# A change to a kernel

A Trainium2 kernel in raw Bass. Each change is traced through the code before it is run; then its result is given, and at the end why.

## The inputs

From the reference program:

~~~python
D_MODEL = 1024
BATCH = 1
SEQ = 512
DEPTH = 1
MIX_WIDTH = D_MODEL
CONV_WIDTH = MIX_WIDTH // 2
CONV_GROUPS = 8
CONV_K = 3
RET_WIDTH = MIX_WIDTH - CONV_WIDTH
RET_HEADS = 4
RET_HEAD_DIM = RET_WIDTH // RET_HEADS
RET_CHUNK = 128
ROPE_BASE = 10000.0
D_FF = 4 * D_MODEL
NORM_EPS = 1e-6
IN_COLS = 3 * CONV_WIDTH + 4 * RET_WIDTH
HEAD_DIM = 64
N_FOX_HEADS = 8
N_DSA_HEADS = 8
N_IDX_HEADS = 4
IDX_DIM = 64
TOPK_MAX = 256
Q_BLOCK = 128
N_BUCKETS = 32
MAX_DISTANCE = 128
D_FF_2 = 4 * D_MODEL
EPS = 1e-6
FOX_W = N_FOX_HEADS * HEAD_DIM
DSA_W = N_DSA_HEADS * HEAD_DIM
SPLIT_SIZES = [
    FOX_W, FOX_W, FOX_W,
    N_FOX_HEADS,
    DSA_W, DSA_W, DSA_W,
    N_IDX_HEADS * IDX_DIM,
    IDX_DIM,
    N_IDX_HEADS,
    D_MODEL, D_MODEL,
]
D_IN = int(sum(SPLIT_SIZES))
SPLIT_POINTS = [int(v) for v in np.cumsum(SPLIT_SIZES)[:-1]]
_drawn_inputs = setup_inputs
def setup_inputs(seed=0):
    out = dict(first_inputs(seed))
    for name, value in second_inputs(seed + 1).items():
        if name != "x":
            out[name + "_2"] = value
    return out
def setup_inputs(seed=0):
    import zlib
    import numpy as np
    out = dict(_drawn_inputs(seed))
    spreads = {}
    factors = {'ret_norm_g': 2.887,
     'g_norm1_2': 5.156,
     'b_forget_2': 7.234,
     'g_norm2_2': 3.928,
     'g_final_2': 2.906}
    for name, (base, spread) in spreads.items():
        noise = np.random.default_rng([zlib.crc32(name.encode()), seed]).standard_normal(out[name].shape)
        drawn = base * np.exp(spread * noise) if base else spread * noise
        out[name] = __import__('jax').numpy.asarray(drawn.astype(out[name].dtype))
    for name, factor in factors.items():
        out[name] = (out[name] * factor).astype(out[name].dtype)
    return out
~~~

## The kernel

This version passes the check below. Parts that the changes do not touch are left out, as marked.

~~~python
from contextlib import ExitStack
import concourse.bass as bass
import numpy as np
from concourse import mybir
F32 = mybir.dt.float32
F32R = mybir.dt.float32r
BF16 = mybir.dt.bfloat16
ALU = mybir.AluOpType
ACT = mybir.ActivationFunctionType
P = 128
T = 512
NT = T // P
D = 1024
KC = D // P
QW = D // 2
NQ = QW // P
DFF = 4 * D
NF = DFF // D
HEADS = 8
HD = 64
IDX_HEADS = 4
# ... lines 22 to 25 left out
BUCKETS = 32
NREL = T + P
MASKED = -3.0e38
TAKEN = -3.4e38
SA, SB, TR, OU = 4, 5, 6, 7
# ... lines 31 to 34 left out
VECS = [("norm1_g", KC), ("conv_w", 3 * NQ), ("conv_norm_g", NQ), ("ret_norm_g", NQ), ("norm2_g", KC),
# ... lines 36 to 42 left out
NVEC = _n
NORMS = ["n1", "n2", "n3", "n4", "n5"]
# ... lines 45 to 47 left out
TAT = {}
# ... lines 49 to 53 left out
SMALL = TAT["sel8"]
def tables():
# ... lines 56 to 63 left out
    n = np.maximum(T - 1 - np.arange(NREL), 0)
    large = 16 + (np.log(np.maximum(n, 1) / 16.0) / np.log(8.0) * 16).astype(np.int64)
    bucket = np.where(n < 16, n, np.minimum(large, BUCKETS - 1))
    t[:BUCKETS, TAT["onehot"]:][:, :NREL] = bucket[None, :] == np.arange(BUCKETS)[:, None]
# ... lines 68 to 72 left out
    for h in range(NQ):
        gamma = 1.0 - 2.0 ** (-5.0 - h)
        diff = np.arange(T)[None, :] - r[:, None]
        t[:, TAT["decay"] + h * T:][:, :T] = np.where(diff >= 0, gamma ** np.maximum(diff, 0), 0.0) * P ** -0.5
# ... lines 77 to 84 stand in the diff
    if not isinstance(n, int) or n > 0:
        eng.wait_ge(sem, n)
class Stage:
    def __init__(self, before, n, k, dmas=()):
        self.base = [b + (before.n if before and s < before.k else 0)
                     for s, b in enumerate(before.base if before else [1] * SLOTS)]
        self.raws = [b + (16 * before.n * before.dmas[s] if before and s < before.k else 0)
                     for s, b in enumerate(before.raws if before else [0] * SLOTS)]
        self.n, self.k = n, k
        self.dmas = list(dmas) or [1] * SLOTS
# ... lines 95 to 98 left out
def build(nc, tab, x, norm1_g, w_in, conv_w, conv_norm_g, ret_norm_g, w_out, norm2_g, w_up, w_down,
# ... lines 100 to 107 left out
    st_out = Stage(st_conv, KC // 4, 4)
# ... lines 109 to 112 left out
    st_out2 = Stage(st_bra, KC // 4, 4)
# ... lines 114 to 116 left out
    with ctx:
        def sb(name, shape, dt=F32, where=ctx):
            return where.enter_context(nc.sbuf_tensor(name, shape, dt))
        sems = {}
        def sem(name):
            if name not in sems:
                sems[name] = ctx.enter_context(nc.semaphore(name))
            return sems[name]
        xres = sb("xres", [P, KC, T])
        u_hi, u_lo = sb("u_hi", [P, KC, T], F32R), sb("u_lo", [P, KC, T], F32R)
        y_hi, y_lo = sb("y_hi", [P, KC, T], F32R), sb("y_lo", [P, KC, T], F32R)
        raw = sb("raw", [P, SLOTS, KC * P])
        w_hi, w_lo = sb("w_hi", [P, SLOTS, KC * P], F32R), sb("w_lo", [P, SLOTS, KC * P], F32R)
        small = sb("small", [P, SMALL])
        ident = small[:, TAT["ident"]:TAT["ident"] + P]
        group64 = small[:, TAT["group64"]:TAT["group64"] + P]
        flip8 = small[:, TAT["flip8"]:TAT["flip8"] + P]
        identb, causalb = sb("identb", [P, P], BF16), sb("causalb", [P, P], BF16)
        ones = sb("ones", [P, P])
        epsc = sb("epsc", [P, 1])
        vec = sb("vec", [P, NVEC])
# ... lines 138 to 143 stand in the diff
        top8 = sb("top8", [P, 8])
        nt = sb("nt", [P, 3, T])
        nsq = sb("nsq", [P, 2, T])
        nrs = sb("nrs", [P, T])
# ... lines 148 to 150 left out
        xtok = sb("xtok", [P, NT, D], where=start)
        start.close()
        acc = sb("acc", [P, 6 * D], where=one)
# ... lines 154 to 166 left out
        vrow = sb("vrow", [NVEC, P], where=pre)
        oneh = sb("oneh", [BUCKETS, NREL], where=pre)
        rbias = sb("rbias", [BUCKETS, HEADS], where=pre)
        fbrow = sb("fbrow", [HEADS, NREL], where=pre)
# ... lines 171 to 175 left out
        m_hi, m_lo = sb("m_hi", [P, KC, T], F32R, where=two), sb("m_lo", [P, KC, T], F32R, where=two)
# ... lines 177 to 180 left out
        index = ExitStack()
# ... lines 182 to 188 left out
        last = ExitStack()
        otok = sb("otok", [P, 2, D], where=last)
        last.close()
        ps = ctx.enter_context(nc.psum_tensor("ps", [P, 8, T], F32))
# ... lines 193 to 199 left out
        def _(sp):
            def load(st, s, i, *pairs):
                if st.raws[s] == 0:
                    sp.wait_ge(sem("x_in0"), 16)
                else:
                    sp.wait_ge(raw_ready[s], st.raws[s])
                wait(sp, lo_ready[s], st.turn(s, i))
                dst = raw[:, s, :].rearrange("p (k m) -> p k m", k=KC)
                for cut, src in pairs:
                    sp.dma_start(cut(dst), src).then_inc(raw_ready[s], 16)
            def whole(dst):
                return dst
            def cols(w, at, n=P):
# ... lines 213 to 220 stand in the diff
            with sp.Fori(0, NQ) as j:
                for s, at in enumerate([W1_CC, W1_CH, W1_CB]):
                    load(st_conv, s, j, (whole, cols(w_in, at + j * P)))
            with sp.Fori(0, KC // 4) as i:
                for s in range(4):
                    load(st_out, s, i, (whole, cols(w_out, i * 4 * P + s * P)))
            def mlp(st, up, down, with_ada):
                with sp.Fori(0, NF) as q:
                    for d in range(2):
                        with sp.Fori(0, 2) as i:
                            for s in range(4):
                                if d == 0:
                                    src = cols(up, q * D + i * 4 * P + s * P)
# ... lines 234 to 238 left out
                                if with_ada and s % 2:
                                    b = s // 2
                                    sp.wait_ge(sem(f"ada_used{b}"), q * 4 + 2 * d + i + 1)
                                    sp.wait_ge(sem("mix_done"), 1)
# ... lines 243 to 253 left out
            sp.wait_ge(sem("ada_sum"), 1)
            sp.wait_ge(sem("brow_out"), 16)
            shifted = bass.AP(bias_rows.tensor, 0, [[1, P], [NREL, HEADS], [1, T]])
            sp.dma_start(ftab[:], shifted).then_inc(sem("shifted_in"), 16)
            sp.dma_start(sel8[:], tab[0:HEADS, TAT["sel8"]:TAT["sel8"] + HEADS * P]).then_inc(sem("sel8_in"), 16)
# ... lines 259 to 271 left out
            for i in range(NT):
                sp.wait_ge(sem("otok0"), i + 1)
                sp.wait_ge(sem("otok1"), i + 1)
                sp.dma_start(out[0, i * P:(i + 1) * P, :], otok[:, i % 2, :]).then_inc(sem(f"out{i % 2}"), 16)
            sp.wait_ge(sem("out0"), 32)
            sp.wait_ge(sem("out1"), 32)
        @block.gpsimd
        def _(pool):
            for s in range(SLOTS):
                pool.sem_inc(lo_ready[s], 1)
            pool.memset(ones[:], 1.0).then_inc(sem("const"), 1)
            pool.memset(epsc[:], EPS).then_inc(sem("const"), 1)
# ... lines 284 to 287 left out
            for st in (st_ret, st_conv, st_out, st_mlp, st_idx, st_att, st_bra, st_out2, st_mlp2):
# ... lines 289 to 291 left out
                else:
                    with pool.Fori(0, st.n) as i:
# ... lines 294 to 296 left out
        def _(pe):
            def unit(st, s, i, r_hi, r_lo, chunk_ready=None, part=(0, KC), cols=P, ks=range(KC), bank=None,
                     opens=True, closes=True):
                bank = s if bank is None else bank
                if opens:
# ... lines 302 to 308 stand in the diff
                    for w, r in ((w_hi, r_hi), (w_hi, r_lo), (w_lo, r_hi)):
                        last = pe.matmul(ps[0:cols, bank, :], w[:, s, c], r[:, k, :],
                                         start=(k == ks[0] and w is w_hi and r is r_hi),
                                         stop=(k == ks[-1] and w is w_lo))
# ... lines 313 to 349 stand in the diff
                last.then_inc(sem(dst_sem), 1)
            def ret_scores(p):
                pe.wait_ge(sem("qk_ready"), 2 * p + 2)
                for b in range(NT):
                    if b >= 2:
                        pe.wait_ge(sem("sdec_ready"), NT * p + b - 1)
                    pe.matmul(ps[:, SA + b % 2, 0:T - b * P], kf[:, b * P:(b + 1) * P], qf[:, b * P:T],
                              start=True, stop=True).then_inc(sem("ret_s"), 1)
            def ret_out(p):
                pe.wait_ge(sem("vtok_ready"), p + 1)
                for b in range(NT):
                    pe.wait_ge(sem("sdec_ready"), NT * p + b + 1)
                    last = pe.matmul(ps[:, OU, b * P:T], vtok[:, b, :], sdec[:, b, 0:T - b * P],
                                     start=(b == 0), stop=(b == NT - 1))
                last.then_inc(sem("ret_o"), 1)
            def ret_sum(p):
                pe.wait_ge(sem("osq_ready"), p + 1)
# ... lines 367 to 373 stand in the diff
                    unit(st_ret, 1, j, u_hi, u_lo)
                if p is not None:
                    ret_out(p)
                pe.wait_ge(sem("vf_ready"), j + 1)
                turn_v(vf, "vf_turned")
                unit(st_ret, 2, j, u_hi, u_lo)
                if p is not None:
                    ret_sum(p)
                unit(st_ret, 3, j, u_hi, u_lo)
# ... lines 383 to 385 left out
            with pe.Fori(1, NQ) as j:
                ret(j, j - 1)
            def conv_sum(p):
                pe.wait_ge(sem("csq_ready"), p + 1)
                pe.matmul(ps[:, SB, :], group64, nsq[:, 1, :], start=True, stop=True
                          ).then_inc(sem("conv_sum"), 1)
            unit(st_conv, 0, 0, u_hi, u_lo)
            ret_scores(NQ - 1)
            unit(st_conv, 1, 0, u_hi, u_lo)
            ret_out(NQ - 1)
            unit(st_conv, 2, 0, u_hi, u_lo)
            ret_sum(NQ - 1)
            with pe.Fori(1, NQ) as j:
                unit(st_conv, 0, j, u_hi, u_lo)
# ... lines 400 to 416 stand in the diff
                        two_units(st, q * 4 + i, u_hi, u_lo, lambda k: pe.wait_ge(sem("norm_u"), before(norm) + k + 1))
                        for s in range(2, 4):
                            unit(st, s, q * 4 + i, u_hi, u_lo)
                    with pe.Fori(0, 2) as i:
                        for s in range(4):
                            unit(st, s, q * 4 + 2 + i, y_hi, y_lo,
                                 (lambda k: pe.wait_ge(sem("mlp_h"), q * KC + (mlp_before(name) + k + 1))) if s == 0 else None)
            square_sum("n2")
            mlp(st_mlp, "mlp", "n2")
            pe.wait_ge(sem("acc_done"), 2 * NF * 4 + 1)
            for m in range(6 * KC):
                last = pe.matmul(ps[:, SB, m:m + 1], acc[:, m * P:(m + 1) * P], ones[:, 0:1], start=True, stop=True)
            last.then_inc(sem("ada_sum"), 1)
            square_sum("n3")
            ready = lambda k: pe.wait_ge(sem("norm_u"), before("n3") + k + 1)
# ... lines 432 to 442 left out
            for i in range(NT):
                last = pe.transpose(ps[:, TR, i * 64:i * 64 + 32 + IDX_HEADS], fw[0:32 + IDX_HEADS, i * P:(i + 1) * P],
                                    ident[0:32 + IDX_HEADS, 0:32 + IDX_HEADS])
            last.then_inc(sem("wi_turned"), 1)
            def idx_scores(n):
                i, h = n // IDX_HEADS + 1, n % IDX_HEADS
                if n == 0:
                    pe.wait_ge(sem("qi_ready"), 3)
                    pe.wait_ge(sem("btab_ready"), HEADS)
# ... lines 452 to 456 left out
            def s_step(p, n, dsa):
# ... lines 458 to 467 left out
                if dsa:
                    last = pe.matmul(ps[:, bank, 0:keys], identb[:], sel[:, i, 0:keys], start=False, stop=True)
                else:
                    last = pe.matmul(ps[:, bank, keys - P:keys], identb[:], causalb[:], start=False, stop=True)
                last.then_inc(sem("att_s"), 1)
            def t_step(p, n):
# ... lines 474 to 479 left out
                for j in range(i + 1):
                    last = pe.transpose(ps[:, TR, j * P:(j + 1) * P], prob[:, n % 2, j * P:(j + 1) * P], ident)
                last.then_inc(sem("att_t"), 1)
            def pv(p, hh):
# ... lines 484 to 487 left out
                for j in range(NT):
                    last = pe.matmul(ps[b:b + HD, OU, j * P:T], vatok[:, j, b:b + HD], probt[:, j, j * P:T],
                                     start=(j == 0), stop=(j == NT - 1))
                last.then_inc(sem("att_o"), 1)
# ... lines 492 to 511 left out
            def halves(st, g, n=3):
                def one_half(s, h):
                    return lambda: unit(st, s, g, u_hi, u_lo, part=(h * KC // 2, (h + 1) * KC // 2),
                                        opens=(h == 0), closes=(h == 1))
# ... lines 516 to 525 left out
            pe.wait_ge(sem("relu_ready"), NT * (NT - 1))
# ... lines 527 to 535 left out
            pe.wait_ge(sem("ftab_ready"), HEADS)
# ... lines 537 to 544 left out
            def branch(m):
                pe.wait_ge(lo_ready[2], st_bra.turn(2, m) + 1)
                wait(pe, bank_free[2], st_bra.turn(2, m))
                for b, k0 in ((2, 0), (SA, NQ)):
                    for k in range(k0, k0 + NQ):
                        pe.wait_ge(sem("att_y"), k + 1)
                        c = slice(k * P, (k + 1) * P)
                        for w, r in ((w_hi, y_hi), (w_hi, y_lo), (w_lo, y_hi)):
                            last = pe.matmul(ps[:, b, :], w[:, 2, c], r[:, k, :],
                                             start=(k == k0 and w is w_hi and r is y_hi),
                                             stop=(k == k0 + NQ - 1 and w is w_lo))
                last.then_inc(used[2], 1)
            att(st_bra, halves(st_bra, 0, 2), 2 * NQ - 1, True)
            branch(0)
            with pe.Fori(1, KC) as m:
# ... lines 560 to 566 stand in the diff
            for i in range(NT):
                for c in range(2):
                    n = 2 * i + c
                    if n >= 4:
                        pe.wait_ge(sem(f"otok{c}"), i - 1)
                    if n == 0:
                        pe.wait_ge(sem("norm_u"), before("n5") + KC)
                    for m in range(4):
                        last = pe.transpose(ps[:, 4 + n % 4, m * P:(m + 1) * P],
                                            xres[:, 4 * c + m, i * P:(i + 1) * P], ident)
                    last.then_inc(sem("o_turned"), 1)
        @block.scalar
        def _(act):
            def ahead(st, s, i):
                t = s + AHEAD
                if t >= st.k:
                    t, i = t - st.k, i + 1
                act.wait_ge(raw_ready[t], st.landed(t, i))
                wait(act, used[t], st.turn(t, i))
                act.activation(w_hi[:, t, :], raw[:, t, :], ACT.Copy).then_inc(hi_ready[t], 1)
# ... lines 587 to 593 stand in the diff
                if name == "n3":
                    act.wait_ge(sem("both_sums"), 2)
                    act.activation(nrs[:], nrs[:], ACT.Sqrt).then_inc(sem("norm_root"), 1)
                    act.activation(nsq[:, 0, :], ps[:, TR, :], ACT.Sqrt, bias=epsc[:, 0:1], scale=1.0 / D
# ... lines 598 to 604 stand in the diff
                        act.wait_ge(sem("norm_t"), before(name) + m + 1)
                        if shift is None:
                            act.activation(u_hi[:, m, :], nt[:, m % 3, :], ACT.Copy).then_inc(sem("norm_hi"), 1)
                        else:
                            act.activation(u_hi[:, m, :], nt[:, m % 3, :], ACT.Identity,
# ... lines 610 to 615 stand in the diff
                    src = src.rearrange("t (j p) -> (t j) p", p=P)
                elif name == "c_2":
                    src = src.rearrange("a (j p) -> (a j) p", p=P)
                else:
                    src = src.rearrange("(j p) -> j p", p=P)
                act.dma_start(vrow[VAT[name]:VAT[name] + n, :], src).then_inc(sem("vrow_in"), 16)
            act.dma_start(oneh[:], tab[0:BUCKETS, TAT["onehot"]:TAT["onehot"] + NREL]).then_inc(sem("bias_in"), 16)
            act.dma_start(rbias[:], rel_bias_2).then_inc(sem("bias_in"), 16)
# ... lines 624 to 645 stand in the diff
                wait(act, sem("vf_turned"), j)
                act.activation(vf[:], ps[:, 0, :], ACT.Copy).then_inc(bank_free[0], 1)
                act.wait_ge(bank_free[0], st_ret.turn(0, j) + 1)
                act.sem_inc(sem("vf_ready"), 1)
            def osq(p):
                act.wait_ge(sem("ret_o"), p + 1)
                act.activation(osb[:], ps[:, OU, :], ACT.Copy).then_inc(sem("osb_ready"), 1)
                act.activation(nsq[:, 0, :], ps[:, OU, :], ACT.Square).then_inc(sem("osq_ready"), 1)
            def ret_root(p):
                act.wait_ge(sem("ret_sum"), p + 1)
                act.activation(nrs[:], ps[:, SA, :], ACT.Sqrt, bias=epsc[:, 0:1], scale=1.0 / P
                               ).then_inc(sem("ret_root"), 1)
            def ret_hi(p):
                act.wait_ge(sem("ret_y"), p + 1)
                act.activation(y_hi[:, ds(NQ + p, 1), :], nt[:, 1:2, :], ACT.Copy).then_inc(sem("ret_hi"), 1)
# ... lines 661 to 680 left out
            def cc(j):
                act.wait_ge(used[0], st_conv.turn(0, j) + 1)
                wait(act, sem("prod_ready"), j)
                act.activation(ccs[:], ps[:, 0, :], ACT.Copy).then_inc(bank_free[0], 1)
            def csq(j):
                act.wait_ge(sem("ycv_done"), j + 1)
                wait(act, sem("conv_sum"), j)
                act.activation(nsq[:, 1, :], ycv[:], ACT.Square).then_inc(sem("csq_ready"), 1)
            def conv_root(p):
                act.wait_ge(sem("conv_sum"), p + 1)
                act.activation(sg[:], ps[:, SB, :], ACT.Sqrt, bias=epsc[:, 0:1], scale=1.0 / HD
                               ).then_inc(sem("conv_root"), 1)
            def conv_hi(p):
                act.wait_ge(sem("conv_t"), p + 1)
                act.activation(y_hi[:, ds(p, 1), :], nt[:, 0:1, :], ACT.Copy).then_inc(sem("conv_hi"), 1)
# ... lines 696 to 718 left out
            def mlp(st, name, next_norm):
                def up(q, i):
                    for s in range(4):
# ... lines 722 to 725 left out
                        act.activation(nsq[:, s % 2, :], ps[:, s, :], ACT.Relu).then_inc(bank_free[s], 1)
# ... lines 727 to 767 left out
            def relu(n):
# ... lines 769 to 774 left out
                act.activation(nsq[:, n % 2, 0:(i + 1) * P], ps[:, SA + n % 2, 0:(i + 1) * P], ACT.Relu,
                               scale=HD ** -0.5).then_inc(sem("relu_ready"), 1)
# ... lines 777 to 792 left out
            def exps(p, a):
                for n in (2 * a, 2 * a + 1):
                    keys = (n % NT + 1) * P
                    act.wait_ge(sem("att_logit"), 8 * p + n + 1)
                    act.activation(prob[:, n % 2, 0:keys], prob[:, n % 2, 0:keys], ACT.Exp, bias=mneg[:, n:n + 1],
                                   scale=-1.0, accum_out=rowsum[:, n:n + 1]).then_inc(sem("att_exp"), 1)
# ... lines 799 to 811 left out
            for h in range(HEADS):
                act.wait_ge(sem("ftab_s"), h + 1)
                if h == 0:
                    act.wait_ge(sem("btab_s"), HEADS)
                act.activation(ftab[:, h, :], ps[:, SA + h % 2, :], ACT.Copy).then_inc(sem("ftab_ready"), 1)
# ... lines 817 to 837 left out
            def gate(s, m):
                act.wait_ge(used[s], st_bra.turn(s, m) + 1)
                wait(act, sem("merged"), m)
                act.activation(nsq[:, s, :], ps[:, s, :], ACT.Sigmoid).then_inc(sem("gate_ready"), 1)
                act.wait_ge(sem("gate_ready"), 2 * m + s + 1)
                act.sem_inc(bank_free[s], 1)
            def m_round(m):
                act.wait_ge(sem("merged"), m + 1)
                act.activation(m_hi[:, ds(m, 1), :], nt[:, 2:3, :], ACT.Copy).then_inc(sem("m_hi"), 1)
# ... lines 847 to 871 left out
            norm("n5", split=False)
            for n in range(1, 2 * NT, 2):
# ... lines 874 to 877 left out
                act.activation(otok[:, i % 2, T:D], ps[:, 4 + n % 4, :], ACT.Copy).then_inc(sem("otok1"), 1)
        @block.vector
        def _(dve):
            def clear_total(name):
                dve.memset(nt[:, 2, :], 0.0).then_inc(sem("total"), 1)
                if name == "n3":
                    dve.memset(nt[:, 1, :], 0.0).then_inc(sem("total_f"), 1)
# ... lines 885 to 891 stand in the diff
                    dve.tensor_tensor(nt[:, 1, :], nt[:, 1, :], sq, ALU.add).then_inc(sem("total_f"), 1)
                    dve.scalar_tensor_tensor(nt[:, 2, :], sq, gsq[:, m:m + 1], nt[:, 2, :], ALU.mult, ALU.add
                                             ).then_inc(sem("total"), 1)
                else:
                    dve.tensor_tensor(nt[:, 2, :], nt[:, 2, :], sq, ALU.add).then_inc(sem("total"), 1)
            def norm(name, gain, dst=True, shift=None):
                if name == "n3":
                    dve.wait_ge(sem("sum_f"), 1)
                    dve.tensor_scalar(nrs[:], ps[:, TR, :], EPS / D, EPS * EPS, ALU.mult, ALU.add
                                      ).then_inc(sem("both_sums"), 1)
                    dve.wait_ge(sem("both_sums"), 1)
                    dve.wait_ge(sem("norm_sum"), NORMS.index(name) + 1)
                    dve.scalar_tensor_tensor(nrs[:], ps[:, SA, :], 1.0 / D, nrs[:], ALU.mult, ALU.add
                                             ).then_inc(sem("both_sums"), 1)
                dve.wait_ge(sem("norm_root"), NORMS.index(name) + 1)
                dve.reciprocal(nrs[:], nrs[:]).then_inc(sem("norm_rinv"), 1)
                dve.wait_ge(sem("norm_rinv"), NORMS.index(name) + 1)
                def lo(m):
                    dve.wait_ge(sem("norm_hi"), before(name) + m + 1)
                    if shift is None:
                        dve.tensor_tensor(u_lo[:, m, :], nt[:, m % 3, :], u_hi[:, m, :], ALU.subtract
                                          ).then_inc(sem("norm_u"), 1)
                    else:
                        dve.scalar_tensor_tensor(u_lo[:, m, :], nt[:, m % 3, :], ada[:, shift + m:shift + m + 1],
                                                 u_hi[:, m, :], ALU.add, ALU.subtract).then_inc(sem("norm_u"), 1)
                for m in range(KC):
                    if not dst:
                        dve.scalar_tensor_tensor(xres[:, m, :], xres[:, m, :], gain(m), nrs[:], ALU.mult, ALU.mult
                                                 ).then_inc(sem("norm_u"), 1)
                        continue
                    if m >= 3:
                        dve.wait_ge(sem("norm_u"), before(name) + m - 2)
                    dve.scalar_tensor_tensor(nt[:, m % 3, :], xres[:, m, :], gain(m), nrs[:], ALU.mult, ALU.mult
                                             ).then_inc(sem("norm_t"), 1)
                    if m >= 1:
                        lo(m - 1)
                if dst:
                    lo(KC - 1)
            def col(name):
                return lambda m: vec[:, VAT[name] + m:VAT[name] + m + 1]
            for s in range(SLOTS):
                dve.sem_inc(bank_free[s], 1)
            for b in range(2):
                dve.sem_inc(sem(f"ada_used{b}"), 1)
            dve.sem_inc(sem("acc_done"), 1)
# ... lines 937 to 955 stand in the diff
            def rotate(s, j, dst):
                dve.wait_ge(used[s], st_ret.turn(s, j) + 1)
                h = P // 2
                dve.wait_ge(sem("rotated"), 2 * j + s - 1) if not (isinstance(j, int) and 2 * j + s - 1 <= 0) else None
                dve.tensor_tensor(nt[0:h, 2, :], ps[h:P, s, :], sinr[h:P, :], ALU.mult).then_inc(sem("swapped"), 1)
                dve.tensor_tensor(nt[h:P, 2, :], ps[0:h, s, :], sinr[0:h, :], ALU.mult).then_inc(sem("swapped"), 1)
                dve.tensor_tensor(dst[:], ps[:, s, :], cosr, ALU.mult).then_inc(bank_free[s], 1)
                dve.wait_ge(sem("swapped"), 4 * j + 2 * s)
                dve.wait_ge(bank_free[s], st_ret.turn(s, j) + 1)
                dve.tensor_tensor(dst[:], dst[:], nt[:, 2, :], ALU.add).then_inc(sem("rotated"), 1)
                dve.wait_ge(sem("rotated"), 2 * j + s)
                dve.sem_inc(sem("qk_ready"), 1)
            def ret_decay(p):
                for b in range(NT):
                    dve.wait_ge(sem("ret_s"), NT * p + b + 1)
                    n = T - b * P
                    dve.tensor_tensor(sdec[:, b:b + 1, 0:n], ps[:, SA + b % 2:SA + b % 2 + 1, 0:n],
                                      decay[:, ds(p, 1), 0:n], ALU.mult).then_inc(sem("sdec_ready"), 1)
            def ret_norm(p):
                dve.wait_ge(sem("ret_root"), p + 1)
                dve.reciprocal(nrs[:], nrs[:]).then_inc(sem("ret_rinv"), 1)
                dve.wait_ge(sem("ret_rinv"), p + 1)
                dve.wait_ge(sem("osb_ready"), p + 1)
                dve.scalar_tensor_tensor(nt[:, 0, :], osb[:], vec[:, ds(VAT["ret_norm_g"] + p, 1)], nrs[:],
                                         ALU.mult, ALU.mult).then_inc(sem("ret_t"), 1)
                dve.wait_ge(sem("ret_t"), p + 1)
                dve.wait_ge(sem("silu_ready"), p + 1)
                dve.tensor_tensor(nt[:, 1, :], nt[:, 0, :], silu[:], ALU.mult).then_inc(sem("ret_y"), 1)
            def ret_lo(p):
                dve.wait_ge(sem("ret_hi"), p + 1)
                dve.tensor_tensor(y_lo[:, ds(NQ + p, 1), :], nt[:, 1:2, :], y_hi[:, ds(NQ + p, 1), :], ALU.subtract
                                  ).then_inc(sem("yret_ready"), 1)
            def silus(j):
                dve.wait_ge(sem("sg_ready"), j + 1)
                wait(dve, sem("ret_y"), j)
                dve.tensor_tensor(silu[:], ps[:, 3, :], sg[:], ALU.mult).then_inc(sem("silu_ready"), 1)
                dve.wait_ge(sem("silu_ready"), j + 1)
                dve.sem_inc(bank_free[3], 1)
# ... lines 994 to 999 stand in the diff
                rotate(2, j, kf)
                ret_norm(j - 1)
                silus(j)
                ret_lo(j - 1)
            def conv(j):
# ... lines 1005 to 1007 left out
                dve.tensor_tensor(prod[:, 2:T + 2], ps[:, 1, :], ccs[:], ALU.mult).then_inc(sem("prod_ready"), 1)
                dve.wait_ge(sem("prod_ready"), j + 1)
                dve.sem_inc(bank_free[1], 1)
                taps = [vec[:, ds(VAT["conv_w"] + t * NQ + j, 1)] for t in range(3)]
                wait(dve, sem("conv_t"), j)
                dve.tensor_scalar(ycv[:], prod[:, 2:T + 2], taps[2], None, ALU.mult).then_inc(sem("conv_y1"), 1)
# ... lines 1014 to 1021 left out
                dve.tensor_tensor(ycv[:], ps[:, 2, :], ycv[:], ALU.mult).then_inc(sem("ycv_done"), 1)
                dve.wait_ge(sem("ycv_done"), j + 1)
                dve.sem_inc(bank_free[2], 1)
            def conv_norm(p):
# ... lines 1026 to 1028 left out
                dve.scalar_tensor_tensor(nt[:, 0, :], ycv[:], vec[:, ds(VAT["conv_norm_g"] + p, 1)], sg[:],
                                         ALU.mult, ALU.mult).then_inc(sem("conv_t"), 1)
# ... lines 1031 to 1038 left out
            with dve.Fori(1, NQ) as j:
# ... lines 1040 to 1044 left out
            def add(st, n, s, i, m, scale, done):
                dve.wait_ge(used[s], st.turn(s, n) + 1)
                dve.wait_ge(bank_free[s], st.turn(s, n))
                dve.scalar_tensor_tensor(xres[:, ds(m, 1), :], ps[:, s:s + 1, :], scale, xres[:, ds(m, 1), :],
                                         ALU.mult, ALU.add).then_inc(sem(done), 1)
                dve.wait_ge(sem(done), i + 1)
# ... lines 1051 to 1060 stand in the diff
                n = q * 4 + 2 * d + i
                dve.wait_ge(sem(f"ada_in{b}"), 16 * (n + 1))
                dve.wait_ge(sem("acc_done"), 2 * n + b + 1)
                a = acc[:, ds(i * 3 * D + b * 3 * D // 2, 3 * D // 2)]
                dve.scalar_tensor_tensor(a, adaw[:, b, :], vec[:, ds(VAT["c_2"] + 2 * q + d, 1)], a,
                                         ALU.mult, ALU.add).then_inc(sem("acc_done"), 1)
                dve.wait_ge(sem("acc_done"), 2 * n + b + 2)
                dve.sem_inc(sem(f"ada_used{b}"), 1)
            def mlp(st, name, scale, with_ada, next_norm):
                def up(q):
                    with dve.Fori(0, 2) as i:
                        for s in range(4):
# ... lines 1073 to 1078 left out
                            dve.tensor_tensor(y_lo[:, m, :], nt[:, s % 2:s % 2 + 1, :], y_hi[:, m, :], ALU.subtract
# ... lines 1080 to 1082 left out
                                ada_piece(q, 0, i, s // 2)
                def down(q, i, last=False):
                    for s in range(4):
                        if with_ada and s % 2:
# ... lines 1087 to 1093 stand in the diff
                    with dve.Fori(0, 2) as i:
                        down(q, i)
                up(NF - 1)
                clear_total(next_norm)
                for i in range(2):
                    down(NF - 1, i, True)
# ... lines 1100 to 1105 stand in the diff
                              ).then_inc(sem("ada_ready"), 1)
            dve.wait_ge(sem("ada_ready"), 1)
            dve.scalar_tensor_tensor(gain1[:], ada[:, KC:2 * KC], 1.0, vec[:, VAT["g_norm1_2"]:VAT["g_norm1_2"] + KC],
                                     ALU.add, ALU.mult).then_inc(sem("gains"), 1)
            dve.scalar_tensor_tensor(gain2[:], ada[:, 4 * KC:5 * KC], 1.0,
                                     vec[:, VAT["g_norm2_2"]:VAT["g_norm2_2"] + KC], ALU.add, ALU.mult
                                     ).then_inc(sem("gains"), 1)
            dve.wait_ge(sem("gains"), 2)
            dve.tensor_tensor(gain1[:], gain1[:], vec[:, VAT["final_norm_g"]:VAT["final_norm_g"] + KC], ALU.mult
                              ).then_inc(sem("gains"), 1)
            dve.wait_ge(sem("gains"), 3)
            norm("n3", lambda m: gain1[:, m:m + 1], shift=0)
            dve.wait_ge(sem("root_f"), 1)
            dve.reciprocal(nsq[:, 0, :], nsq[:, 0, :]).then_inc(sem("rinv_f"), 1)
            dve.wait_ge(sem("rinv_f"), 1)
            for m in range(KC):
                g = VAT["final_norm_g"] + m
                dve.scalar_tensor_tensor(xres[:, m, :], xres[:, m, :], vec[:, g:g + 1], nsq[:, 0, :],
                                         ALU.mult, ALU.mult).then_inc(sem("x_final"), 1)
# ... lines 1125 to 1127 left out
            for h in range(HEADS):
                dve.wait_ge(sem("btab_s"), h + 1)
                dve.tensor_copy(btab[:, h, :], ps[:, SA + h % 2, :]).then_inc(sem("btab_ready"), 1)
            dve.wait_ge(sem("fw_ready"), 1)
            dve.wait_ge(sem("norm_u"), before("n3") + KC)
            f = fw[0:HEADS, :]
            dve.tensor_scalar(nt[0:HEADS, 1, :], f, bfor[:, 0:1], None, ALU.add).then_inc(sem("fgate_z"), 1)
            dve.tensor_scalar(nt[0:HEADS, 2, :], f, bfor[:, 0:1], 0.0, ALU.add, ALU.min).then_inc(sem("fgate_z"), 1)
            dve.wait_ge(sem("fgate_z"), 2)
            dve.scalar_tensor_tensor(nt[0:HEADS, 1, :], nt[0:HEADS, 2, :], -2.0, nt[0:HEADS, 1, :],
                                     ALU.mult, ALU.add).then_inc(sem("fgate_abs"), 1)
            dve.memset(nrs[0:HEADS, :], 1.0).then_inc(sem("fgate_one"), 1)
            dve.wait_ge(sem("wi_turned"), 1)
            for i in range(NT):
                last = dve.tensor_scalar(wtok[:, IDX_HEADS * i:IDX_HEADS * (i + 1)],
                                         ps[:, TR, i * 64 + 32:i * 64 + 32 + IDX_HEADS], IDX_HEADS ** -0.5, None, ALU.mult)
            last.then_inc(sem("wtok_ready"), 1)
# ... lines 1145 to 1152 left out
            for n in range(IDX_HEADS * (NT - 1)):
# ... lines 1154 to 1158 left out
                if h == 0:
                    dve.tensor_scalar(wk, nsq[:, n % 2, 0:keys], w, 0.0, ALU.mult, ALU.add).then_inc(sem("idx_acc"), 1)
# ... lines 1161 to 1244 left out
                dve.wait_ge(sem("m_hi"), m + 1)
                dve.tensor_tensor(m_lo[:, ds(m, 1), :], nt[:, 2:3, :], m_hi[:, ds(m, 1), :], ALU.subtract
                                  ).then_inc(sem("m_ready"), 1)
            with dve.Fori(0, KC) as m:
                merge_branches(m)
            dve.wait_ge(sem("m_ready"), KC)
# ... lines 1251 to 1277 left out
~~~

## The check

Each version is built for the chip and then run in the instruction-level simulator with its race detector on. The run must end, and the outputs must be finite and agree with the reference within bounds. A version can fail by a data race, a semaphore race, a deadlock, NaN or inf, wrong values, a read of memory that it has not written, or a refusal by the build. The simulator fills memory that was never written with NaN and refuses most reads of bytes that still belong to an earlier tile.

## Change 1, to the kernel above

~~~diff
--- before.py
+++ after.py
@@ -77,8 +77,6 @@
     return t
 def before(name):
     return KC * NORMS.index(name)
-def total_before(name):
-    return (KC + 1) * NORMS.index(name)
 def mlp_before(name):
     return NF * KC * MLPS.index(name)
 def wait(eng, sem, n):
@@ -138,6 +136,8 @@
         ada = sb("ada", [P, 6 * KC])
         gain1, gain2 = sb("gain1", [P, KC]), sb("gain2", [P, KC])
         gsq = sb("gsq", [P, KC])
+        gones = sb("gones", [P, P])
+        rootc = sb("rootc", [P, NT])
         bfor = sb("bfor", [HEADS, 1])
         rowsum, rinv, mneg = sb("rowsum", [P, 8]), sb("rinv", [P, 8]), sb("mneg", [P, 8])
         wtok = sb("wtok", [P, NT * IDX_HEADS])
@@ -213,8 +213,6 @@
                 return w.rearrange("(k p) n -> p k n", p=P)[:, :, ds(at, n)]
             for i in range(NT):
                 sp.dma_start(xtok[:, i, :], x[0, i * P:(i + 1) * P, :]).then_inc(sem(f"x_in{i}"), 16)
-                if i == 0:
-                    sp.dma_start(small[:], tab[:, 0:SMALL]).then_inc(sem("small_in"), 16)
             with sp.Fori(0, NQ) as j:
                 for s, at in enumerate([W1_RV, W1_RQ, W1_RK, W1_RG]):
                     load(st_ret, s, j, (whole, cols(w_in, at + j * P)))
@@ -302,7 +300,7 @@
                     pe.wait_ge(lo_ready[s], st.turn(s, i) + 1)
                     wait(pe, bank_free[s], st.turn(s, i))
                 last = None
-                for k in range(*part):
+                for k in ks[part[0]:part[1]]:
                     if chunk_ready:
                         chunk_ready(k)
                     c = slice(k * P, k * P + cols)
@@ -313,37 +311,48 @@
                 if closes:
                     last.then_inc(used[s], 1)
             def square_sum(name):
+                pe.wait_ge(sem("total"), before(name) - KC + KC)
+                pe.matmul(ps[:, SA, :], ones[:], nt[:, 2, :], start=True, stop=False)
                 if name == "n3":
-                    pe.wait_ge(sem("total_f"), KC + 1)
-                    pe.matmul(ps[:, TR, :], ones[:], nt[:, 1, :], start=True, stop=True).then_inc(sem("sum_f"), 1)
-                pe.wait_ge(sem("total"), total_before(name) + KC + 1)
-                pe.matmul(ps[:, SA, :], ones[:], nt[:, 2, :], start=True, stop=True).then_inc(sem("norm_sum"), 1)
-            def two_units(st, i, r_hi, r_lo, chunk_ready):
-                for k in range(KC):
+                    pe.wait_ge(sem("total_f"), KC)
+                    pe.matmul(ps[:, TR, :], ones[:], nt[:, 1, :], start=True, stop=False)
+                pe.wait_ge(sem("norm_sq"), before(name) + KC)
+                if name == "n3":
+                    pe.matmul(ps[:, TR, :], ones[:], nsq[:, (KC - 1) % 2, :], start=False, stop=True
+                              ).then_inc(sem("sum_f"), 1)
+                    pe.wait_ge(sem("gones"), 1)
+                pe.matmul(ps[:, SA, :], gones[:] if name == "n3" else ones[:], nsq[:, (KC - 1) % 2, :],
+                          start=False, stop=True).then_inc(sem("norm_sum"), 1)
+            def two_units(st, i, r_hi, r_lo, chunk_ready, ks=range(KC), part=(0, KC)):
+                for n in range(*part):
                     for s in range(2):
-                        unit(st, s, i, r_hi, r_lo, chunk_ready if s == 0 else None, part=(k, k + 1),
-                             opens=(k == 0), closes=(k == KC - 1))
+                        unit(st, s, i, r_hi, r_lo, chunk_ready if s == 0 else None, part=(n, n + 1), ks=ks,
+                             opens=(n == 0), closes=(n == KC - 1))
             for s in range(SLOTS):
                 pe.sem_inc(used[s], 1)
             pe.wait_ge(sem("small_in"), 16)
-            pe.wait_ge(sem("vrow_in"), 16 * len(VECS))
-            pe.transpose(ps[:, 3, 0:NVEC], vrow[:], ident[0:NVEC, 0:NVEC]).then_inc(sem("vec_turned"), 1)
-            pe.wait_ge(sem("bias_in"), 32)
-            pe.matmul(ps[0:HEADS, 1, :], rbias[:], oneh[:, 0:T], start=True, stop=True)
-            pe.matmul(ps[0:HEADS, 2, 0:P], rbias[:], oneh[:, T:NREL], start=True, stop=True
-                      ).then_inc(sem("brow_done"), 1)
+            for i in range(NT):
+                pe.wait_ge(sem(f"x_in{i}"), 16)
+                for m in range(KC):
+                    t = pe.transpose(ps[:, m, i * P:(i + 1) * P], xtok[:, i, m * P:(m + 1) * P], ident)
+                    if i == NT - 1:
+                        t.then_inc(sem("x_turned"), 1)
+            pe.wait_ge(sem("const"), 2)
             for m in range(KC):
-                if m >= 4:
-                    pe.wait_ge(sem("x_ready"), m - 3)
-                for i in range(NT):
-                    if m == 0:
-                        pe.wait_ge(sem(f"x_in{i}"), 16)
-                    last = pe.transpose(ps[:, 4 + m % 4, i * P:(i + 1) * P], xtok[:, i, m * P:(m + 1) * P], ident)
-                last.then_inc(sem("x_turned"), 1)
-            pe.wait_ge(sem("const"), 2)
-            pe.wait_ge(sem("x_ready"), KC)
-            pe.wait_ge(sem("brow_read"), 2)
-            square_sum("n1")
+                pe.wait_ge(sem("norm_sq"), m + 1)
+                if m == 0:
+                    pe.wait_ge(sem("x_ready"), 1)
+                last = pe.matmul(ps[:, 0, :], ones[:], nsq[:, m % 2, :], start=(m == 0), stop=(m == KC - 1))
+                last.then_inc(sem("n1_added" if m < KC - 1 else "norm_sum"), 1)
+                if m == 2:
+                    pe.wait_ge(sem("vrow_in"), 16 * len(VECS))
+                    pe.wait_ge(sem("x_ready"), 2)
+                    pe.transpose(ps[:, 1, 0:NVEC], vrow[:], ident[0:NVEC, 0:NVEC]).then_inc(sem("vec_turned"), 1)
+            def bias_rows_made():
+                pe.wait_ge(sem("bias_in"), 32)
+                pe.matmul(ps[0:HEADS, 2, :], rbias[:], oneh[:, 0:T], start=True, stop=True)
+                pe.matmul(ps[0:HEADS, 3, 0:P], rbias[:], oneh[:, T:NREL], start=True, stop=True
+                          ).then_inc(sem("brow_done"), 1)
             def turn_v(src, dst_sem):
                 for i in range(NT):
                     last = pe.transpose(ps[:, TR, i * P:(i + 1) * P], src[:, i * P:(i + 1) * P], ident)
@@ -367,7 +376,12 @@
                 pe.matmul(ps[:, SA, :], ones[:], nsq[:, 0, :], start=True, stop=True).then_inc(sem("ret_sum"), 1)
             def ret(j, p):
                 if p is None:
+                    pe.wait_ge(sem("x_ready"), KC)
+                    bias_rows_made()
+                    pe.wait_ge(sem("norm_root"), 1)
+                    pe.wait_ge(sem("vec_ready"), 1)
                     two_units(st_ret, j, u_hi, u_lo, lambda k: pe.wait_ge(sem("norm_u"), before("n1") + k + 1))
+                    pe.wait_ge(sem("brow_read"), 2)
                 else:
                     unit(st_ret, 0, j, u_hi, u_lo)
                     ret_scores(p)
@@ -400,17 +414,19 @@
                 unit(st_conv, 1, j, u_hi, u_lo)
                 conv_sum(j - 1)
                 unit(st_conv, 2, j, u_hi, u_lo)
-            conv_sum(NQ - 1)
-            def wout(st, r_hi, r_lo, ready):
-                with pe.Fori(0, KC // 4) as i:
-                    for s in range(4):
-                        unit(st, s, i, r_hi, r_lo, ready if s == 0 else None)
             def y_ready(k):
                 if k < NQ:
                     pe.wait_ge(sem("ycv_ready"), k + 1)
                 else:
                     pe.wait_ge(sem("yret_ready"), k - NQ + 1)
-            wout(st_out, y_hi, y_lo, y_ready)
+            order = [NQ + k for k in range(NQ)] + list(range(NQ))
+            two_units(st_out, 0, y_hi, y_lo, y_ready, order, (0, NQ))
+            conv_sum(NQ - 1)
+            two_units(st_out, 0, y_hi, y_lo, y_ready, order, (NQ, KC))
+            for s in range(2, 4):
+                unit(st_out, s, 0, y_hi, y_lo)
+            for s in range(4):
+                unit(st_out, s, 1, y_hi, y_lo)
             def mlp(st, name, norm):
                 with pe.Fori(0, NF) as q:
                     with pe.Fori(0, 2) as i:
@@ -560,7 +576,11 @@
                 unit(st_bra, 0, m, u_hi, u_lo)
                 unit(st_bra, 1, m, u_hi, u_lo)
                 branch(m)
-            wout(st_out2, m_hi, m_lo, lambda k: pe.wait_ge(sem("m_ready"), k + 1))
+            two_units(st_out2, 0, m_hi, m_lo, lambda k: pe.wait_ge(sem("m_ready"), k + 1))
+            for s in range(2, 4):
+                unit(st_out2, s, 0, m_hi, m_lo)
+            for s in range(4):
+                unit(st_out2, s, 1, m_hi, m_lo)
             square_sum("n4")
             mlp(st_mlp2, "mlp2", "n4")
             square_sum("n5")
@@ -587,7 +607,7 @@
             def square(name, m, x_sem, x0, n=None):
                 n = m if n is None else n
                 act.wait_ge(sem(x_sem), x0 + m + 1)
-                act.wait_ge(sem("total"), total_before(name) + m)
+                act.wait_ge(sem("total"), before(name) - KC + m)
                 act.activation(nsq[:, n % 2:n % 2 + 1, :], xres[:, ds(m, 1), :], ACT.Square
                                ).then_inc(sem("norm_sq"), 1)
             def norm(name, shift=None, split=True):
@@ -598,7 +618,7 @@
                                    ).then_inc(sem("root_f"), 1)
                 else:
                     act.wait_ge(sem("norm_sum"), NORMS.index(name) + 1)
-                    act.activation(nrs[:], ps[:, SA, :], ACT.Sqrt, bias=epsc[:, 0:1], scale=1.0 / D
+                    act.activation(nrs[:], ps[:, 0 if name == "n1" else SA, :], ACT.Sqrt, bias=epsc[:, 0:1], scale=1.0 / D
                                    ).then_inc(sem("norm_root"), 1)
                 if split:
                     for m in range(KC):
@@ -610,6 +630,7 @@
                                            bias=ada[:, shift + m:shift + m + 1]).then_inc(sem("norm_hi"), 1)
             for s in range(SLOTS):
                 act.sem_inc(hi_ready[s], 1)
+            act.dma_start(small[:], tab[:, 0:SMALL]).then_inc(sem("small_in"), 16)
             for name, n in VECS:
                 src = rows[name]
                 if name == "conv_w":
@@ -624,22 +645,25 @@
             act.dma_start(bfor[:], b_forget_2.rearrange("(h a) -> h a", a=1)).then_inc(sem("bfor_in"), 16)
             act.dma_start(rope[:], tab[:, TAT["cos"]:TAT["cos"] + 2 * T].rearrange("p (a t) -> p a t", a=2)
                           ).then_inc(sem("rope_in"), 16)
+            for m in range(KC):
+                act.wait_ge(sem("x_turned"), m + 1)
+                if m >= 2:
+                    act.wait_ge(sem("n1_added"), m - 1)
+                act.activation(nsq[:, m % 2, :], ps[:, m, :], ACT.Square).then_inc(sem("norm_sq"), 1)
             for s in range(AHEAD):
                 act.wait_ge(raw_ready[s], st_ret.landed(s, 0))
                 act.activation(w_hi[:, s, :], raw[:, s, :], ACT.Copy).then_inc(hi_ready[s], 1)
+            act.wait_ge(sem("const"), 2)
+            norm("n1")
             act.wait_ge(sem("brow_done"), 1)
-            act.activation(fbrow[:, 0:T], ps[0:HEADS, 1, :], ACT.Copy).then_inc(sem("brow_read"), 1)
-            act.activation(fbrow[:, T:NREL], ps[0:HEADS, 2, 0:P], ACT.Copy).then_inc(sem("brow_read"), 1)
+            act.activation(fbrow[:, 0:T], ps[0:HEADS, 2, :], ACT.Copy).then_inc(sem("brow_read"), 1)
+            act.activation(fbrow[:, T:NREL], ps[0:HEADS, 3, 0:P], ACT.Copy).then_inc(sem("brow_read"), 1)
             act.wait_ge(sem("brow_read"), 2)
             act.dma_start(bias_rows, fbrow[:]).then_inc(sem("brow_out"), 16)
-            act.wait_ge(sem("const"), 2)
             act.wait_ge(sem("vec_turned"), 1)
             act.wait_ge(sem("brow_out"), 16)
             act.dma_start(decay[:], tab[:, TAT["decay"]:TAT["decay"] + NQ * T].rearrange("p (a t) -> p a t", a=NQ)
                           ).then_inc(sem("decay_in"), 16)
-            for m in range(KC):
-                square("n1", m, "x_ready", 0)
-            norm("n1")
             def ret_act(j, p):
                 ahead(st_ret, 0, j)
                 act.wait_ge(used[0], st_ret.turn(0, j) + 1)
@@ -885,7 +909,7 @@
             def add_square(name, m, n=None):
                 n = m if n is None else n
                 dve.wait_ge(sem("norm_sq"), before(name) + m + 1)
-                dve.wait_ge(sem("total"), total_before(name) + m + 1)
+                dve.wait_ge(sem("total"), before(name) - KC + m + 1)
                 sq = nsq[:, n % 2, :]
                 if name == "n3":
                     dve.wait_ge(sem("total_f"), m + 1)
@@ -937,19 +961,15 @@
             dve.wait_ge(sem("small_in"), 16)
             dve.tensor_copy(identb[:], ident).then_inc(sem("masks"), 1)
             dve.tensor_copy(causalb[:], small[:, TAT["causal"]:TAT["causal"] + P]).then_inc(sem("masks"), 1)
-            dve.wait_ge(sem("vec_turned"), 1)
-            dve.tensor_copy(vec[:], ps[:, 3, 0:NVEC]).then_inc(sem("vec_ready"), 1)
             dve.memset(prod[:, 0:2], 0.0).then_inc(sem("prod_zero"), 1)
-            clear_total("n1")
             for m in range(KC):
                 dve.wait_ge(sem("x_turned"), m + 1)
-                dve.tensor_copy(xres[:, m, :], ps[:, 4 + m % 4, :]).then_inc(sem("x_ready"), 1)
-                if m > 0:
-                    add_square("n1", m - 1)
-            add_square("n1", KC - 1)
-            dve.wait_ge(sem("brow_out"), 16)
-            dve.memset(acc[:], 0.0).then_inc(sem("acc_zero"), 1)
+                dve.wait_ge(sem("norm_sq"), m + 1)
+                dve.tensor_copy(xres[:, m, :], ps[:, m, :]).then_inc(sem("x_ready"), 1)
+            dve.wait_ge(sem("vec_turned"), 1)
+            dve.tensor_copy(vec[:], ps[:, 1, 0:NVEC]).then_inc(sem("vec_ready"), 1)
             dve.wait_ge(sem("vec_ready"), 1)
+            dve.wait_ge(sem("x_ready"), KC)
             norm("n1", col("norm1_g"))
             dve.wait_ge(sem("rope_in"), 16)
             dve.wait_ge(sem("decay_in"), 16)
@@ -994,6 +1014,8 @@
             rotate(1, 0, qf)
             rotate(2, 0, kf)
             silus(0)
+            dve.wait_ge(sem("brow_out"), 16)
+            dve.memset(acc[:], 0.0).then_inc(sem("acc_zero"), 1)
             with dve.Fori(1, NQ) as j:
                 ret_decay(j - 1)
                 rotate(1, j, qf)
@@ -1051,10 +1073,11 @@
                 dve.sem_inc(bank_free[s], 1)
             def wout(st, scale, done, next_norm):
                 clear_total(next_norm)
-                with dve.Fori(0, KC // 4) as i:
+                for i in range(KC // 4):
                     for s in range(4):
                         add(st, i, s, i * 4 + s, i * 4 + s, scale(i * 4 + s), done)
-                        add_square(next_norm, i * 4 + s, s)
+                        if i * 4 + s < KC - 1:
+                            add_square(next_norm, i * 4 + s)
             wout(st_out, lambda m: 1.0, "x_mixed", "n2")
             norm("n2", col("norm2_g"))
             def ada_piece(q, d, i, b):
@@ -1087,7 +1110,7 @@
                             ada_piece(q, 1, i, s // 2)
                         add(st, q * 4 + 2 + i, s, q * KC + i * 4 + (mlp_before(name) + s), i * 4 + s,
                             scale(i * 4 + s), "mlp_x")
-                        if last:
+                        if last and i * 4 + s < KC - 1:
                             add_square(next_norm, i * 4 + s)
                 with dve.Fori(0, NF - 1) as q:
                     up(q)
@@ -1100,6 +1123,8 @@
             dve.wait_ge(sem("acc_zero"), 1)
             dve.tensor_tensor(gsq[:], vec[:, VAT["final_norm_g"]:VAT["final_norm_g"] + KC],
                               vec[:, VAT["final_norm_g"]:VAT["final_norm_g"] + KC], ALU.mult).then_inc(sem("gsq"), 1)
+            dve.wait_ge(sem("gsq"), 1)
+            dve.tensor_scalar(gones[:], ones[:], gsq[:, KC - 1:KC], None, ALU.mult).then_inc(sem("gones"), 1)
             mlp(st_mlp, "mlp", lambda m: 1.0, True, "n3")
             dve.wait_ge(sem("ada_sum"), 1)
             dve.tensor_tensor(ada[:], ps[:, SB, 0:6 * KC], vec[:, VAT["b_ada_2"]:VAT["b_ada_2"] + 6 * KC], ALU.add
~~~

### Trace

1. Hunks in order.
- `total_before` is removed; users move to `before(name) - KC`.
- New SBUF `gones` [P,P] and `rootc` [P,NT].
- The `small` DMA moves from the SP queue to the ACT queue.
- `unit` iterates `ks[part[0]:part[1]]`.
- `square_sum` splits into a matmul on `nt[:,2,:]` plus one on the last square (`nsq` slot 1) in SA, and for n3 also one on `nt[:,1,:]` plus one on the last square in TR. `two_units` gains `ks` and `part`.
- PE start: x transposes fill banks 0..7, the n1 sum goes to bank 0, `vec` to bank 1, bias rows to banks 2 and 3.
- `ret(None)` gains four waits and the bias rows.
- `wout` on PE is unrolled, with a reordered K, and `conv_sum(NQ - 1)` sits inside.
- `st_out2` is unrolled likewise.
- ACT: `square` base; n1 root from bank 0; squares straight from PSUM; `norm("n1")` earlier.
- DVE: xres copies from bank m, no n1 totals, `acc` memset later, last add skipped, `gones` made.

2. Count of `total`. For n2, `clear_total` gives 1 and adds m=0..6 give 7, so 8 in all. `square_sum` waits `before(name) - KC + KC` = 8 for n2, 16 for n3, 24 for n4, 32 for n5; each norm contributes 8. `add_square` m=0 waits 1 (after the clear), m=3 waits 4, m=6 waits 7. No n1 contribution remains, and the base for n2 is 0. The counts agree. `total_f` reaches 1+7=8, the `KC` waited.

3. Does `square` protect its two slots? m=2 waits total 2, which is add 0 done; m=7 waits 7, add 5 done. m=0 of n2 waits 0, a trivial wait of the kind n1 had before. Slot 0 was last read by `ret_sum(NQ-1)`, whose result ACT awaits in `ret_root` before reaching this. Slot 1 at m=1 follows `conv_sum(NQ-1)`, which precedes the completion of `st_out` unit 0 on PE. Both slots are clear.

4. `square_sum` at the end. Square 7 lies in slot `(KC - 1) % 2` = 1, and PE waits `norm_sq` at `before(name) + KC`: 16 for n2, with n1 supplying 8 from the new PSUM squares. Could ACT overwrite slot 1, or DVE `nt` 2, too early? Both wait for `norm_root` or `norm_sum`, raised by or after the last matmul (at n3 ACT waits `both_sums` 2, which DVE raises after its `norm_sum` wait); the Trainium skill's tensor page says matmuls complete in program order, so the earlier nt read is done too. The SA group has start on the first and stop on the second; TR and SA are different banks, so `first_mm` in one does not clear the other.

5. n3 weights. `gones[p,c] = gsq[p,7]`, so the matmul adds sum over p of gsq·sq, what the skipped add would have given. DVE waits `gsq` 1 before reading the scalar, and PE waits `gones` 1. `ones` on DVE: Pool's write reaches PE through `const` 2, then norm_sum, norm_root, DVE. All operands are F32 in SBUF starting at partition 0, legal.

6. PE start. Transposes run i outer, m inner, and `x_turned` rises only for i=3, when bank m has its fourth piece. ACT waits m+1 and squares bank m; DVE waits `x_turned` and `norm_sq` m+1, then copies the same bank. So ACT and DVE are never in one bank together: at m=0 ACT has finished before DVE begins, and ACT may be at bank 1. PE at that time writes higher banks.

7. n1 sum: m=0 waits `norm_sq` 1 and `x_ready` 1 before overwriting bank 0. ACT's square m=2 waits `n1_added` 1, m=7 waits 6: PE has added m-2. `n1_added` rises for m=0..6, and m=7 raises `norm_sum` to 1. The n2 sum makes 2, matching `NORMS.index(name) + 1`. At m=2 PE waits `vrow_in` and `x_ready` 2, then writes bank 1. ACT's read of bank 1 is implied by DVE's wait. The vrow DMAs are issued ahead of ACT's squares, so no cycle.

8. After the sum. `x_ready` 8 precedes banks 2 and 3. Is bank 0 rewritten by `two_units` before ACT's root? `pe.wait_ge(sem("norm_root"), 1)` stands in front. Bank 1 has `vec_ready` 1 in front. Units 2 and 3 come after `brow_read` 2. ACT reads bank 2 only after `brow_done`, raised on the second matmul. The banks hold.

9. Start-up deadlock? ACT: squares, first weight slots, `norm("n1")`, then `brow_done`. DVE norm needs `norm_root`, vec and x_ready. PE issues the bias rows before waiting `norm_root`. DVE waits `decay_in` only after its norm, and ACT issues that DMA after its own norm. No circular wait.

10. Moved memory. DVE no longer waits `brow_out` before the norm, but the norm writes `nt`, `nrs` and `u_lo` only, outside `pre`. The next DVE writes come after `decay_in`, issued once ACT has seen `brow_out` and `vec_turned`. `acc` overlays xtok (24 KiB against 16 KiB); its memset still waits `brow_out`, and all transposes are done by then. Its first reader follows `acc_zero`. `small`: PE and DVE wait `small_in` 16 before use.

11. `unit` indexing. `order` is 4,5,6,7,0,1,2,3. First half takes 4..7, with start at k==4; second takes 0..3, with stop at k==3. `opens` occurs at n=0 and `closes` at n=7, once each. `y_ready` gives yret 1..4 then ycv 1..4. `halves` keeps the default range. Callers in omitted lines that pass `ks` with `part` are not visible.

12. Could the first half block `conv_sum(NQ - 1)`? It needs yret 4, banks 0 and 1 (freed by `cc` and `prod` of j=3), and the weights of slots 0 and 1. None of the printed producers waits for conv_sum(3). Weight splitting is `ahead`, with AHEAD slots prepared in advance; AHEAD and the ACT order after the conv loop are left out. If slot 1 were split only after `conv_root(3)`, PE and ACT would wait on each other. The loop `for s in range(AHEAD)` suggests more than one slot, but does not prove it. conv_sum writes SB, apart from open groups in 0 and 1.

13. DVE `wout` unrolled: `add` has waits 1..8 on `done`, bank_free turns for n=0 and 1; square parity of m equals that of s. ACT's hidden loop still makes eight squares as far as the counts require. `st_out2` waits `m_ready` k+1 once for the pair of units, and the later units follow on the same engine.

14. Space grows by 512 + 16 bytes a partition; the full total cannot be formed, and `rootc` is unused.

15. Weighing: no printed fault is found. The riskiest new access is the n1 sum overwriting bank 0, closed by `pe.wait_ge(sem("x_ready"), 1)`, with bank 0's reuse closed by `norm_root`. The remaining doubt is the hidden prefetch order around `conv_sum(NQ - 1)`, which would be a deadlock. The forecast is a pass.

Verdict before the run: it passes the check (chance of passing: 77 in 100).

### Result

The version passed the check.

## Why change 1 passed

A near version failed with a data race:

~~~text
PsumBankConflict: PSUM bank conflict (core 0): Activation READ(ps) and the earlier DVE READ(ps) both use PSUM bank 4, partitions 0-31, and nothing orders them: the earlier instruction is DVE instruction #8 and engine Activation is only synchronized with DVE instructions through #5.
Prior Instruction I-5006 : DVE TensorCopy wait:S[norm_sq]>=5 out=[dt.float32@xres_set+2048:[[4096, 128], [1, 512]]] in=[dt.float32@ps_set+2048:[[4096, 128], [1, 512]]]  update:S[x_ready]++1
[cut]
~~~

From that version to this one:

~~~diff
--- before.py
+++ after.py
@@ -619,5 +619,5 @@
                 else:
                     act.wait_ge(sem("norm_sum"), NORMS.index(name) + 1)
-                    act.activation(nrs[:], ps[:, SA, :], ACT.Sqrt, bias=epsc[:, 0:1], scale=1.0 / D
+                    act.activation(nrs[:], ps[:, 0 if name == "n1" else SA, :], ACT.Sqrt, bias=epsc[:, 0:1], scale=1.0 / D
                                    ).then_inc(sem("norm_root"), 1)
                 if split:
~~~

The n1 sum now lives in bank 0: `last = pe.matmul(ps[:, 0, :], ones[:], nsq[:, m % 2, :]...`. The easiest slip was the ACT root, which must read that same bank, and `ps[:, 0 if name == "n1" else SA, :]` does. Bank 0 is quiet then. PE's `pe.wait_ge(sem("x_ready"), 1)` put DVE's copy before the sum, ACT waits `norm_sum`, and PE holds `two_units` back with `pe.wait_ge(sem("norm_root"), 1)`.

The near version reads `ps[:, SA, :]`, bank 4, for n1. In this start-up bank 4 holds transposed x, chunk m=4. The named DVE instruction waits `norm_sq` 5 and is the copy of that chunk. ACT's knowledge of DVE comes through `norm_sum` from PE, and PE had waited only `x_ready` 2, the copy of m=1. Counted over the printed DVE instructions, two mask copies and a memset come first, so that copy is #5 and the m=4 copy is #8, as the message says.

The rule that two engines may not use one bank and quadrant unordered, reads included, is in the message and in the Trainium skill's PSUM page. Even if ordered, bank 4 would give the root of x instead of the sum (not run).

On a chip. No chip run of this version is shown, and a pass in the simulator leaves that open.

The trace in hindsight. The forecast was right. Steps 7 and 8 decided it: step 7 orders DVE's copy before the sum enters bank 0, and step 8 keeps bank 0 until the root has been read. Step 1 noted "n1 root from bank 0", but no step asked what a read of SA would meet. Recounted: `total` reaches 8, 16, 24 and 32; ACT's m=7 waits `n1_added` 6, which is sums 0 to 5; `gones` and `rootc` add 512 + 16 bytes. Step 12 rested on left-out lines, the value of AHEAD and ACT's order after the conv loop; the run settles its deadlock doubt. Step 11's unseen callers and step 14's unformed space total are settled too.

To carry over. When a sum moves to another PSUM bank, check that its reader moved with it, and that the semaphore chain to that reader covers every other engine's last access to the bank it reads, plain reads included.
